# A change to a kernel

A Trainium2 kernel in Tile. Each change is traced through the code before it is run; then its result is given, and at the end why.

## The inputs

From the reference program:

~~~python
D_MODEL = 1024
BATCH = 1
SEQ = 2048
DEPTH = 1
GRID_W = 64
CTX_LEN = 256
N_MIXERS = 4
D_FF = 4 * D_MODEL
N_MOD = 6
EPS = 1e-6
CONV_W = 3
HG_HEAD_DIM = 128
HG_HEADS = D_MODEL // HG_HEAD_DIM
HG_CHUNK = 32
S5_GROUP = 16
S5_GROUPS = D_MODEL // S5_GROUP
S5_STATE = 64
S5_DT_MIN = 1e-3
S5_DT_MAX = 1e-1
NA_HEADS = 16
NA_HEAD_DIM = D_MODEL // NA_HEADS
NA_ROWS = 8
NA_COLS = 16
NA_STRIP = 2 * NA_COLS
kernel_name = 'hybrid_interleaved_dit_block'
_drawn_inputs = setup_inputs
def setup_inputs(seed: int = 0) -> dict:
    key = jax.random.key(seed)
    keys = iter(jax.random.split(key, 32))
    f32 = jnp.float32
    def normal(shape, std):
        return jax.random.normal(next(keys), shape, f32) * std
    n_a, n_b, n_c, n_d = (_layers_of(m) for m in range(N_MIXERS))
    d = D_MODEL
    lam_shape = (n_c, 2, S5_GROUPS, S5_STATE)
    return {
        'x': normal((BATCH, SEQ, d), 1.0),
        'c': normal((BATCH, d), 1.0),
        'ctx': normal((BATCH, CTX_LEN, d), 1.0),
        'c_ctx': normal((d,), 1.0),
        'ada_w': normal((DEPTH, d, N_MOD * d), 0.5 * d ** -0.5),
        'ada_b': normal((DEPTH, N_MOD * d), 0.02),
        'norm_gains': 1.0 + normal((DEPTH, 4, d), 0.02),
        'mlp_w_in': normal((DEPTH, d, D_FF), d ** -0.5),
        'mlp_w_out': normal((DEPTH, D_FF, d), D_FF ** -0.5),
        'sc_w_in': normal((n_a, d, 3 * d), d ** -0.5),
        'sc_conv': normal((n_a, CONV_W, d), CONV_W ** -0.5),
        'sc_w_out': normal((n_a, d, d), d ** -0.5),
        'hg_w_in': normal((n_b, d, 5 * d), d ** -0.5),
        'hg_lower_bound': normal((DEPTH, d), 0.1),
        'hg_norm': 1.0 + normal((n_b, d), 0.02),
        'hg_w_out': normal((n_b, d, d), d ** -0.5),
        's5_lam_re': -0.5 + normal(lam_shape, 0.01),
        's5_lam_im': math.pi * jnp.arange(S5_STATE, dtype=f32) + normal(lam_shape, 0.01),
        's5_log_dt': jax.random.uniform(next(keys), (n_c, 2, S5_GROUPS), f32,
                                        math.log(S5_DT_MIN), math.log(S5_DT_MAX)),
        's5_b_re': normal((n_c, S5_GROUPS, S5_STATE, S5_GROUP), (2 * S5_GROUP) ** -0.5),
        's5_b_im': normal((n_c, S5_GROUPS, S5_STATE, S5_GROUP), (2 * S5_GROUP) ** -0.5),
        's5_c_re': normal((n_c, 2, S5_GROUPS, S5_GROUP, S5_STATE), (2 * S5_STATE) ** -0.5),
        's5_c_im': normal((n_c, 2, S5_GROUPS, S5_GROUP, S5_STATE), (2 * S5_STATE) ** -0.5),
        's5_d': normal((n_c, d), 1.0),
        's5_w_glu': normal((n_c, d, 2 * d), d ** -0.5),
        'na_w_qkv': normal((n_d, d, 3 * d), d ** -0.5),
        'na_rpb': normal((n_d, NA_HEADS, 2 * NA_ROWS - 1, 2 * NA_COLS - 1), 0.1),
        'na_w_out': normal((n_d, d, d), d ** -0.5),
    }
def setup_inputs(seed=0):
    import zlib
    import numpy as np
    out = dict(_drawn_inputs(seed))
    spreads = {}
    factors = {'norm_gains': 3.828}
    for name, (base, spread) in spreads.items():
        noise = np.random.default_rng([zlib.crc32(name.encode()), seed]).standard_normal(out[name].shape)
        drawn = base * np.exp(spread * noise) if base else spread * noise
        out[name] = jnp.asarray(drawn.astype(out[name].dtype))
    for name, factor in factors.items():
        out[name] = (out[name] * factor).astype(out[name].dtype)
    return out
~~~

## The kernel

This version passes the check below.

~~~python
from contextlib import ExitStack
import numpy as _np
import concourse.bass as bass
import concourse.tile as tile
from concourse import mybir
from concourse._compat import with_exitstack
F32 = mybir.dt.float32
F32R = mybir.dt.float32r
AF = mybir.ActivationFunctionType
ALU = mybir.AluOpType
P = 128
D = 1024
SEQ = 2048
DFF = 4096
KT = D // P
TB = 512
NB = SEQ // TB
KP = KT // 2
NS = NB // 2
NCH = DFF // D
EPS = 1e-6
PRODUCTS = (("a", "11", "11"), ("b", "S1", "T1"), ("a", "S2", "T2"), ("c", "12", "21"), ("a", "S3", "T3"),
            ("b", "S4", "22"), ("a", "22", "T4"))
TARGETS = ((0, 0, True), (1, 1, True), (0, 1, True), (0, 0, False), (1, 1, False), (0, 1, False), (1, 0, True))
@with_exitstack
def conv_block_kernel(ctx: ExitStack, tc: tile.TileContext, xt, c, cols, ada, w_first, w_sci, w_sco, w_in, w_out,
                      out):
    nc = tc.nc
    const = ctx.enter_context(tc.tile_pool(name="const", bufs=1))
    work = ctx.enter_context(tc.tile_pool(name="work", bufs=2))
    psum = ctx.enter_context(tc.tile_pool(name="psum", bufs=1, space=bass.MemoryType.PSUM))
    dram = ctx.enter_context(tc.tile_pool(name="dram", bufs=1, space=bass.MemoryType.DRAM))
    bufs = {"ts": 41, "wf": 4, "wr": 7}
    def sbuf(shape, dtype, tag, n, name):
        return work.tile(shape, dtype, tag=tag, bufs=n, name=name)
    def pair(name, tag="ts", dtype=F32):
        return sbuf([P, 2, TB], dtype, tag, bufs[tag], name)
    open_pairs = {}
    def half(kind, name):
        t = open_pairs.pop(kind, None)
        if t is not None:
            return t[:, 1]
        t = open_pairs[kind] = pair(name)
        return t[:, 0]
    def tmp_tile(name):
        return half("tmp", name)
    def stat_tile(name):
        return half("stat", name)
    def y_tiles(name):
        pairs = [pair(f"{name}_{i}") for i in range(KT // 2)]
        return [t[:, s] for t in pairs for s in range(2)]
    def load(src, name, tag="ts"):
        t = pair(name, tag)
        nc.sync.dma_start(t, src)
        return t
    def dram_pair(name):
        return dram.tile([P, 2, TB], F32, name=name)
    def halves(src, name, tag):
        hi, lo = pair(f"{name}_hi", tag, F32R), pair(f"{name}_lo", tag, F32R)
        split(hi, lo, src)
        return hi, lo
    def flat(t):
        return t.rearrange("p s n -> p (s n)")
    def acc_bank(name):
        return psum.tile([P, TB], F32, tag="acc", bufs=6, name=name)
    def tp_bank(name):
        return psum.tile([P, TB], F32, tag="tp", bufs=2, name=name)
    h_buf = [[dram_pair(f"hb{s}_{k}") for k in range(KT)] for s in range(NS)]
    r_buf = [dram_pair(f"rb{s}") for s in range(NS)]
    c_sb = flat(pair("c_sb"))
    nc.sync.dma_start(c_sb, bass.AP(tensor=c.tensor, offset=c.offset, ap=[[0, P], [1, D]]))
    xt0 = [load(xt[0, i], f"xt0_{i}") for i in range(KT // 2)]
    cols_sb = const.tile([P, 13, KT], F32, name="cols_sb")
    nc.sync.dma_start(cols_sb, cols)
    gain_sb, adab_sb, convw_sb = cols_sb[:, 0:4], cols_sb[:, 4:10], cols_sb[:, 10:13]
    onesf = const.tile([P, P], F32, name="onesf")
    nc.vector.memset(onesf, 1.0)
    zeros = tmp_tile("zeros")
    nc.vector.memset(zeros, 0.0)
    ones = const.tile([P, P], F32R, name="ones")
    nc.vector.tensor_copy(ones, onesf)
    silu = flat(pair("silu"))
    nc.scalar.activation(silu, c_sb, AF.Sigmoid)
    nc.vector.tensor_mul(silu, silu, c_sb)
    root_warm = const.tile([P, 1], F32, name="root_warm")
    nc.scalar.activation(root_warm, silu[:, 0:1], AF.Abs_reciprocal_sqrt)
    sb1 = const.tile([P, 2, KT], F32, name="sb1")
    nc.vector.tensor_scalar(sb1, adab_sb[:, 1:5:3, :], 1.0, None, op0=ALU.add)
    mods = const.tile([P, 6, KT], F32, name="mods")
    sh1, sc1, G2, sh2, sc2, G5 = (mods[:, m] for m in range(6))
    ucarry = const.tile([P, KT, 3], F32, name="ucarry")
    warm = acc_bank("warm")
    for i in range(5):
        nc.tensor.matmul(warm, onesf, zeros, start=True, stop=True)
    def split(dst_hi, dst_lo, src, eng=nc.vector):
        nc.scalar.copy(dst_hi, src)
        eng.tensor_sub(dst_lo, src, dst_hi.bitcast(F32))
    def load_weights(src, name, n=D, eng=nc.vector):
        raw, hi, lo = flat(pair(f"{name}_raw", "wf")), *(flat(pair(f"{name}_{x}", "wr", F32R)) for x in ("hi", "lo"))
        nc.sync.dma_start(raw[:, :n], src)
        split(hi[:, :n], lo[:, :n], raw[:, :n], eng)
        return hi, lo
    def terms(lhs, rhs):
        (lh, ll), (rh, rl) = lhs, rhs
        return (lh, rh), (lh, rl), (ll, rh)
    def mm3(ps, lhs, rhs, first, last):
        for i, (l, r) in enumerate(terms(lhs, rhs)):
            nc.tensor.matmul(ps, l, r, start=first and i == 0, stop=last and i == 2)
    def project(w, a, ps, ts=slice(0, TB)):
        for k in range(len(a)):
            s = slice(k * P, (k + 1) * P)
            mm3(ps, (w[0][:, s], w[1][:, s]), (a[k][0][:, ts], a[k][1][:, ts]), k == 0, k == len(a) - 1)
    class RootMean:
        def __init__(self, name, n=TB, apart=0, eng=nc.vector):
            self.name, self.n, self.acc, self.eps = name, n, None, EPS * D / P
            self.left, self.apart, self.eng = apart, None, eng
        def add(self, src):
            self.left -= 1
            sq = stat_tile(f"{self.name}_sq")[:, :self.n]
            nc.scalar.activation(sq, src, AF.Square)
            if self.left == 0:
                self.apart = sq
            elif self.acc is None:
                self.acc = sq
            elif self.eps:
                nc.vector.scalar_tensor_tensor(self.acc, sq, self.eps, self.acc, op0=ALU.add, op1=ALU.add)
                self.eps = 0
            else:
                self.eng.tensor_add(self.acc, self.acc, sq)
        def rows(self):
            name, n = self.name, self.n
            ps = tp_bank(f"{name}_ps")[:, :n]
            t = pair(f"{name}_parts", "ts", F32R)
            hi, lo = t[:, 0], t[:, 1]
            split(hi, lo, self.acc)
            nc.tensor.matmul(ps, ones, hi, start=True, stop=False)
            nc.tensor.matmul(ps, ones, lo, start=False, stop=True)
            return self.rows_of(ps)
        def sums(self):
            ps = tp_bank(f"{self.name}_ps")[:, :self.n]
            nc.tensor.matmul(ps, onesf, self.acc, start=True, stop=False)
            nc.tensor.matmul(ps, onesf, self.apart, start=False, stop=True)
            return ps
        def rows_of(self, ps):
            name, n = self.name, self.n
            v, c = stat_tile(f"{name}_v")[:, :n], stat_tile(f"{name}_c")[:, :n]
            nc.scalar.activation(c, ps, AF.Abs_reciprocal_sqrt, scale=1.0 / D)
            nc.vector.scalar_tensor_tensor(v, ps, -0.5 / D, c, op0=ALU.mult, op1=ALU.mult)
            nc.vector.tensor_mul(v, v, c)
            r = half("row", f"{name}_r")[:, :n]
            self.last = nc.vector.scalar_tensor_tensor(r, v, 1.5, c, op0=ALU.add, op1=ALU.mult)
            return r
    def scaled(src, k, r, sc, name):
        v = tmp_tile(f"{name}_v")
        return v, nc.vector.scalar_tensor_tensor(v, src, sc[:, k:k + 1], r, op0=ALU.mult, op1=ALU.mult).ins
    def shifted(v, k, sh, name):
        t = pair(f"{name}_parts", "ts", F32R)
        hi, lo = t[:, 0], t[:, 1]
        nc.scalar.activation(hi, v, AF.Identity, bias=sh[:, k:k + 1])
        nc.vector.scalar_tensor_tensor(lo, v, sh[:, k:k + 1], hi.bitcast(F32), op0=ALU.add, op1=ALU.subtract)
        return hi, lo
    def modulated(src, k, r, sc, sh, name):
        return shifted(scaled(src, k, r, sc, name)[0], k, sh, name)
    def mod_sum(m, j, t):
        nc.sync.dma_start(t, ada[m, j])
        nc.vector.scalar_tensor_tensor(t, t, 1.0, silu, op0=ALU.mult, op1=ALU.mult, accum_out=mods[:, m, j:j + 1])
    def mod_tile(j):
        for m in range(2):
            mod_sum(m, j, flat(pair(f"ada{j}_{m}")))
        s = slice(j, j + 1)
        nc.vector.tensor_add(sh1[:, s], sh1[:, s], adab_sb[:, 0, s])
        nc.vector.scalar_tensor_tensor(sc1[:, s], sc1[:, s], sb1[:, 0, s], gain_sb[:, 0, s], op0=ALU.add, op1=ALU.mult)
    def mod_rest(m):
        for j in range(KT):
            mod_sum(m, j, flat(pair(f"adar{m}_{j}", "wf")))
            yield
        d = mods[:, m]
        if m == 3:
            nc.vector.tensor_add(d, d, adab_sb[:, 3])
        elif m == 4:
            nc.vector.tensor_add(d, d, sb1[:, 1])
            nc.vector.tensor_mul(d, d, gain_sb[:, 2])
        else:
            nc.vector.tensor_add(d, d, adab_sb[:, m])
            nc.vector.tensor_mul(d, d, gain_sb[:, 1 if m == 2 else 3])
        yield
    gated, parts = {}, {}
    def gate_split(q, j):
        t = pair(f"gs{q}_{j}", "ts", F32R)
        gh, gl = t[:, 0], t[:, 1]
        split(gh, gl, gated.pop((q, j)))
        parts[q, j] = gh, gl
    def gate(q, j, pc, pv, pb):
        cs = tmp_tile(f"cs{q}_{j}")
        nc.scalar.copy(cs, pc)
        n = TB + 3
        u = sbuf([P, n], F32, "cu", 2, f"u{q}_{j}")
        b = sbuf([P, n], F32, "cb", 2, f"b{q}_{j}")
        if q == 0:
            nc.vector.memset(u[:, 0:2], 0.0)
        else:
            nc.vector.tensor_copy(u[:, 0:2], ucarry[:, j, 0:2])
            nc.vector.tensor_copy(b[:, 0:1], ucarry[:, j, 2:3])
        nc.vector.tensor_mul(u[:, 2:2 + TB], cs, pv)
        nc.scalar.copy(b[:, 1:1 + TB], pb)
        lo, hi = (1 if q == 0 else 0), TB
        if q == NB - 1:
            nc.vector.memset(u[:, 2 + TB:3 + TB], 0.0)
            hi = TB + 1
        else:
            nc.vector.tensor_copy(ucarry[:, j, 0:2], u[:, TB:TB + 2])
            nc.vector.tensor_copy(ucarry[:, j, 2:3], b[:, TB:TB + 1])
        t = sbuf([P, n], F32, "ct", 1, f"t{q}_{j}")
        nc.vector.tensor_scalar(t[:, lo:hi], u[:, lo + 1:hi + 1], convw_sb[:, 1, j:j + 1], None, op0=ALU.mult)
        nc.vector.scalar_tensor_tensor(t[:, lo:hi], u[:, lo:hi], convw_sb[:, 0, j:j + 1], t[:, lo:hi],
                                       op0=ALU.mult, op1=ALU.add)
        nc.vector.scalar_tensor_tensor(t[:, lo:hi], u[:, lo + 2:hi + 2], convw_sb[:, 2, j:j + 1], t[:, lo:hi],
                                       op0=ALU.mult, op1=ALU.add)
        if q > 0:
            nc.vector.tensor_mul(gated[q - 1, j][:, TB - 1:TB], t[:, 0:1], b[:, 0:1])
            gate_split(q - 1, j)
        if j % 2 == 0:
            t2 = pair(f"g{q}_{j}")
            gated[q, j], gated[q, j + 1] = t2[:, 0], t2[:, 1]
        g = gated[q, j]
        nc.vector.tensor_mul(g[:, 0:hi - 1], t[:, 1:hi], b[:, 1:hi])
    def conv_in(q, a, js=range(KT)):
        for j in js:
            ps = []
            for m in range(3):
                w = load_weights(w_sci[j, m], f"wc{q}_{j}_{m}")
                ps.append(acc_bank(f"c{q}_{j}_{m}"))
                project(w, a, ps[m])
            for _ in range(3):
                next(background, None)
            gate(q, j, *ps)
    def conv_out(q):
        g = [parts.pop((q, k)) for k in range(KT)]
        y, ssy = y_tiles(f"y{q}"), RootMean(f"ry{q}")
        for j in range(KT):
            w = load_weights(w_sco[j], f"wo{q}_{j}")
            ps = acc_bank(f"y{q}_{j}_ps")
            project(w, g, ps)
            nc.scalar.copy(y[j], ps)
            ssy.add(y[j])
        r = ssy.rows()
        ssh = RootMean(f"rh{q}")
        for i in range(KT // 2):
            xr = load(xt[q, i], f"xr{q}_{i}")
            for s in range(2):
                j = 2 * i + s
                nc.vector.scalar_tensor_tensor(y[j], y[j], G2[:, j:j + 1], r, op0=ALU.mult, op1=ALU.mult)
                nc.vector.tensor_add(xr[:, s], y[j], xr[:, s])
                ssh.add(xr[:, s])
                nc.gpsimd.dma_start(h_buf[q // 2][j][:, q % 2], xr[:, s])
        nc.gpsimd.dma_start(r_buf[q // 2][:, q % 2], ssh.rows())
    def m_of(s):
        r = load(r_buf[s], f"r2_{s}")
        res = []
        for k in range(KT):
            v = load(h_buf[s][k], f"hm{s}_{k}")
            hi, lo = pair(f"m{s}_{k}_hi", "ts", F32R), pair(f"m{s}_{k}_lo", "ts", F32R)
            nc.vector.scalar_tensor_tensor(v, v, sc2[:, k:k + 1], r, op0=ALU.mult, op1=ALU.mult)
            nc.scalar.activation(hi, v, AF.Identity, bias=sh2[:, k:k + 1])
            nc.vector.scalar_tensor_tensor(lo, v, sh2[:, k:k + 1], hi.bitcast(F32), op0=ALU.add, op1=ALU.subtract)
            res.append((hi, lo))
        return res
    h_store = [[[[dram_pair(f"hs{s}_{ch}_{kp}_{i}") for i in range(7)] for kp in range(KP)] for ch in range(NCH)]
               for s in range(NS)]
    def features(y, name, to):
        y0, y2, y3 = y
        y1 = pair(f"{name}_y1")
        nc.vector.tensor_sub(y1[:, 0], y0[:, 1], y0[:, 0])
        nc.vector.tensor_sub(y2[:, 1], y3[:, 0], y0[:, 1])
        nc.vector.tensor_sub(y1[:, 1], y3[:, 0], y1[:, 0])
        nc.vector.tensor_sub(y3[:, 1], y2[:, 0], y1[:, 1])
        t = pair(f"{name}_11", "ts", F32R)
        split(t[:, 0], t[:, 1], y0[:, 0])
        tiles = [t]
        for i, x in enumerate((y1, y2, y3)):
            tiles += halves(x, f"{name}_{i}", "ts")
        for i, t in enumerate(tiles):
            nc.sync.dma_start(to[i], t.bitcast(F32))
    def hidden(s, ch, kp, m):
        name = f"{s}_{ch}_{kp}"
        w = []
        for h in range(2):
            raw = load(w_in[ch, kp, :, 2 * h:2 * h + 2], f"wi{name}_{h}", "wf")
            w.append(halves(raw, f"wi{name}_{h}", "wr"))
        e = [pair(f"e{name}_{i}") for i in range(3)]
        for i in range(2):
            for q in range(2):
                ps = acc_bank(f"hid{name}_{i}_{q}")
                for k in range(KT):
                    cs = slice(k % KP * P, (k % KP + 1) * P)
                    mm3(ps, tuple(t[:, i, cs] for t in w[k // KP]), tuple(t[:, q] for t in m[k]), k == 0, k == KT - 1)
                nc.scalar.activation(e[0][:, q] if i == 0 else e[1 + q][:, 0], ps, AF.Relu)
        for t in (e[0], e[1][:, 0], e[2][:, 0]):
            nc.scalar.activation(t, t, AF.Square)
        features(e, f"h{name}", h_store[s][ch][kp])
    def one(res, name, t):
        res[name] = t[:, 0], t[:, 1]
    def two(res, names, tiles):
        for i, n in enumerate(names):
            res[n] = tuple(t[:, i] for t in tiles)
    def load_hidden(s, ch):
        tiles = [[None] * 7 for _ in range(KP)]
        for group in ((0,), (1, 2), (3, 4), (5, 6)):
            for kp in range(KP):
                for i in group:
                    t = tiles[kp][i] = pair(f"h{kp}_{i}", "ts", F32R)
                    nc.gpsimd.dma_start(t, h_store[s][ch][kp][i].bitcast(F32R))
        sets = []
        for x in tiles:
            res = {}
            one(res, "11", x[0])
            for i, names in enumerate((("T1", "T2"), ("21", "T3"), ("22", "T4"))):
                two(res, names, x[1 + 2 * i:3 + 2 * i])
            sets.append(res)
        return sets
    def lone(src, name, tag):
        t = pair(name, tag, F32R)
        split(t[:, 0], t[:, 1], src)
        return t
    WEIGHTS = ("11",), ("S1", "S2"), ("12", "22"), ("S3", "S4")
    def weights(src, name, res):
        x0, xa = (pair(f"{name}_x{i}", "wf") for i in range(2))
        nc.sync.dma_start(x0, src[:, 0:2])
        nc.sync.dma_start(xa, src[:, 2:4])
        yield
        tiles = [lone(x0[:, 0], f"{name}_11", "wr")]
        one(res, "11", tiles[0])
        yield
        xs = pair(f"{name}_xs", "wf")
        nc.vector.tensor_add(xs[:, 0], x0[:, 1], xa[:, 1])
        nc.vector.tensor_sub(xs[:, 1], xs[:, 0], x0[:, 0])
        tiles += halves(xs, f"{name}_s12", "wr")
        two(res, WEIGHTS[1], tiles[1:3])
        yield
        nc.vector.tensor_sub(xs[:, 0], x0[:, 0], x0[:, 1])
        nc.vector.tensor_sub(xs[:, 1], xa[:, 0], xs[:, 1])
        tiles += halves(xa, f"{name}_a2", "wr")
        two(res, WEIGHTS[2], tiles[3:5])
        yield
        tiles += halves(xs, f"{name}_s34", "wr")
        two(res, WEIGHTS[3], tiles[5:7])
        yield
    def product(a, b, e, name, add, between):
        banks = {}
        for m, ((bank, an, bn), (i, j, first)) in enumerate(zip(PRODUCTS, TARGETS)):
            new = bank not in banks
            if new:
                banks[bank] = psum.tile([P, TB], F32, tag="acc", bufs=6, name=f"{name}_{bank}")
            ps = banks[bank]
            for kp in range(KP):
                cs = slice(kp * P, (kp + 1) * P)
                (lh, ll), (rh, rl) = a[an], b[kp][bn]
                for n, (l, r) in enumerate(((lh, rh), (lh, rl), (ll, rh))):
                    nc.tensor.matmul(ps, l[:, cs], r, start=new and kp == 0 and n == 0,
                                     stop=kp == KP - 1 and n == 2, skip_group_check=True)
            dst = e[1 + j][:, 0] if i and len(e) == 3 else e[i][:, j]
            with tc.high_priority():
                if first and not add:
                    nc.scalar.copy(dst, ps)
                else:
                    nc.vector.tensor_add(dst, ps, dst)
            between(m)
    class PairRootMean:
        def __init__(self, name):
            self.name, self.acc, self.eps = name, None, EPS * D / P
        def add(self, x):
            sq = pair(f"{self.name}_sq")
            nc.scalar.activation(sq, x, AF.Square)
            if self.acc is None:
                self.acc = sq
            elif self.eps:
                nc.vector.scalar_tensor_tensor(self.acc, sq, self.eps, self.acc, op0=ALU.add, op1=ALU.add)
                self.eps = 0
            else:
                nc.vector.tensor_add(self.acc, self.acc, sq)
        def rows(self):
            r, v = pair(f"{self.name}_r"), pair(f"{self.name}_v")
            hi, lo = halves(self.acc, self.name, "ts")
            for i in range(2):
                ps = tp_bank(f"{self.name}_ps{i}")
                nc.tensor.matmul(ps, ones, hi[:, i], start=True, stop=False)
                nc.tensor.matmul(ps, ones, lo[:, i], start=False, stop=True)
                nc.scalar.activation(r[:, i], ps, AF.Abs_reciprocal_sqrt, scale=1.0 / D)
                nc.vector.scalar_tensor_tensor(v[:, i], ps, -0.5 / D, r[:, i], op0=ALU.mult, op1=ALU.mult)
                nc.vector.tensor_mul(v[:, i], v[:, i], r[:, i])
                nc.vector.scalar_tensor_tensor(r[:, i], v[:, i], 1.5, r[:, i], op0=ALU.add, op1=ALU.mult)
            return r
    f_buf = [dram_pair(f"fb{k}") for k in range(KT)]
    def finish(s, f, ss):
        r = ss.rows()
        for k in range(KT):
            h = load(h_buf[s][k], f"hr{s}_{k}")
            t = f[k] if s else load(f_buf[k], f"fr{k}")
            nc.vector.scalar_tensor_tensor(t, t, G5[:, k:k + 1], r, op0=ALU.mult, op1=ALU.mult)
            nc.vector.tensor_add(h, t, h)
            nc.sync.dma_start(out[s, k], h)
            yield
    def x_rows(q):
        ss = RootMean(f"rx{q}")
        for i in range(KT // 2):
            t = load(xt[q, i], f"xs{q}_{i}")
            for h in range(2):
                ss.add(t[:, h])
        return ss.rows()
    def a_of(q, r):
        res = []
        for i in range(KT // 2):
            t = load(xt[q, i], f"xt{q}_{i}")
            for h in range(2):
                k = 2 * i + h
                res.append(modulated(t[:, h], k, r, sc1, sh1, f"a{q}_{k}"))
        return res
    later = {}
    background = (s for m in (2, 3, 4, 5) for s in mod_rest(m))
    ps, ss = tp_bank("rx0_ps"), RootMean("rx0")
    for i in range(KT // 2):
        sq = [stat_tile(f"rx0_{i}_{h}") for h in range(2)]
        nc.scalar.activation(sq[0], xt0[i][:, 0], AF.Square)
        if i < KT // 2 - 1:
            nc.scalar.activation(sq[1], xt0[i][:, 1], AF.Square)
        else:
            nc.vector.tensor_mul(sq[1], xt0[i][:, 1], xt0[i][:, 1])
        nc.vector.scalar_tensor_tensor(sq[0], sq[1], ss.eps * 2 / KT, sq[0], op0=ALU.add, op1=ALU.add)
        nc.tensor.matmul(ps, onesf, sq[0], start=i == 0, stop=i == KT // 2 - 1)
    r = ss.rows_of(ps)
    a, ps, first = [], [acc_bank(f"c0_{i}") for i in range(6)], None
    for k in range(KT):
        with tc.issue_after(first) if k else ExitStack():
            mod_tile(k)
        v, ins = scaled(xt0[k // 2][:, k % 2], k, r, sc1, f"a0_{k}")
        first = first or ins
        a.append(shifted(v, k, sh1, f"a0_{k}"))
        w = load_weights(w_first[k], f"w0_{k}", 6 * P, nc.gpsimd)
        for t in range(3):
            for i in range(6):
                s = slice(i * P, (i + 1) * P)
                l, m = terms((w[0][:, s], w[1][:, s]), a[k])[t]
                nc.tensor.matmul(ps[i], l, m, start=k == 0 and t == 0, stop=k == KT - 1 and t == 2)
    for j in range(2):
        gate(0, j, *ps[3 * j:3 * j + 3])
    conv_in(0, a, range(2, 5))
    r = x_rows(1)
    conv_in(0, a, range(5, 7))
    a1 = a_of(1, r)
    conv_in(0, a, range(7, 8))
    for q in range(1, NB):
        a = a1
        conv_in(q, a, range(4))
        if q < NB - 1:
            r = x_rows(q + 1)
        conv_in(q, a, range(4, 8))
        if q < NB - 1:
            a1 = a_of(q + 1, r)
        else:
            for j in range(KT):
                gate_split(q, j)
            later["m"] = m_of(0)
        for _ in background:
            pass
        conv_out(q - 1)
    conv_out(NB - 1)
    def run_makers(makers, i, then):
        def between(m):
            if m == 1 and then:
                then()
            if m in (1, 3, 5, 6):
                next(makers[i + 1], None)
            if m == 5:
                next(makers[i + 2], None)
        return between
    rest = iter(())
    for s in range(NS):
        for ch in range(NCH):
            for kp in range(KP):
                if s and (ch, kp) == (0, 2):
                    rest = finish(0, f, ss)
                hidden(s, ch, kp, later["m"])
                if (ch, kp) > (1, 0):
                    next(rest, None)
        for _ in rest:
            pass
        units = [(ch, jp) for ch in range(NCH) for jp in range(KP)]
        ws = [{} for _ in units]
        makers = [weights(w_out[jp, ch], f"wf{s}_{ch}_{jp}", w) for (ch, jp), w in zip(units, ws)] + [iter(())] * 2
        for _ in range(5):
            next(makers[0])
        next(makers[1])
        later["h"] = load_hidden(s, 0)
        f, ss = [pair(f"f{s}_{j}") for j in range(KT)], PairRootMean(f"rf{s}")
        def fetch():
            if ch < NCH - 1:
                later["h"] = load_hidden(s, ch + 1)
            elif s < NS - 1:
                later["m"] = m_of(s + 1)
        for i, (ch, jp) in enumerate(units):
            h = later["h"]
            js = jp, jp + KP
            e = [f[j] for j in js]
            product(ws[i], h, e, f"f{s}_{ch}_{jp}", ch > 0, run_makers(makers, i, fetch if jp == KP - 1 else None))
            if ch == NCH - 1:
                for j in js:
                    ss.add(f[j])
                    if s == 0:
                        nc.sync.dma_start(f_buf[j], f[j])
    for _ in finish(NS - 1, f, ss):
        pass
_INS = ["xt", "c", "cols", "ada", "w_first", "w_sci", "w_sco", "w_in", "w_out"]
def _layout(i):
    sci = i["sc_w_in"][0].reshape(KT, P, 3, KT, P)[:, :, [1, 2, 0]]
    return {
        "xt": i["x"][0].T.reshape(KT // 2, 2, P, NB, TB).transpose(3, 0, 2, 1, 4),
        "c": i["c"],
        "cols": _np.concatenate([i["norm_gains"][0], i["ada_b"][0].reshape(6, D), i["sc_conv"][0]])
                   .reshape(13, KT, P).transpose(2, 0, 1),
        "ada": i["ada_w"][0].T.reshape(6, KT, P, D),
        "w_first": sci[:, :, :, :2].transpose(0, 1, 3, 2, 4).reshape(KT, P, 6 * P),
        "w_sci": sci.transpose(3, 2, 1, 0, 4).reshape(KT, 3, P, D),
        "w_sco": i["sc_w_out"][0].reshape(KT, P, KT, P).transpose(2, 1, 0, 3).reshape(KT, P, D),
        "w_in": i["mlp_w_in"][0].reshape(2, KP, P, NCH, 2, KP, P).transpose(3, 5, 2, 0, 4, 1, 6)
                 .reshape(NCH, KP, P, 4, TB),
        "w_out": i["mlp_w_out"][0].reshape(NCH, 2, KP, P, 2, KP, P).transpose(5, 0, 3, 1, 4, 2, 6)
                  .reshape(KP, NCH, P, 4, TB),
    }
def kernel(**inputs):
    import concourse.bacc as _bacc
    import concourse.tile as _tile
    from concourse.bass_utils import run_bass_kernel_spmd as _run
    nc = _bacc.Bacc("TRN2", target_bir_lowering=False, num_devices=1, dynamic_dma_scratch_size=1024)
    laid = _layout({k: _np.asarray(v) for k, v in inputs.items()
                    if k in ("x", "c", "ada_w", "ada_b", "norm_gains", "mlp_w_in", "mlp_w_out", "sc_w_in", "sc_conv",
                             "sc_w_out")})
    arrays, args = {}, []
    for name in _INS:
        a = _np.ascontiguousarray(laid[name])
        arrays[f"in_{name}_dram"] = a
        args.append(nc.dram_tensor(f"in_{name}_dram", a.shape, F32, kind="ExternalInput").ap())
    args.append(nc.dram_tensor("out_0_dram", (NS, KT, P, 2, TB), F32, kind="ExternalOutput").ap())
    with _tile.TileContext(nc, schedule_with_timeline_sim=True) as tc:
        conv_block_kernel(tc, *args)
    r = _run(nc, [arrays], core_ids=[0])
    y = _np.asarray(r.results[0]["out_0_dram"])
    return y.transpose(0, 3, 4, 1, 2).reshape(1, SEQ, D)
~~~

## The check

Each version is built for the chip and then run in the instruction-level simulator with its race detector on. The run must end, and the outputs must be finite and agree with the reference within bounds. A version can fail by a data race, a semaphore race, a deadlock, NaN or inf, wrong values, a read of memory that it has not written, or a refusal by the build. The simulator fills memory that was never written with NaN and refuses most reads of bytes that still belong to an earlier tile. Tile gives a tile its slot at its first write; tiles of one tag take their slots in the order in which the code first writes them, while other ready work may be reordered; a deadlock over slots is found when the kernel is built.

## Change 1, to the kernel above

~~~diff
--- before.py
+++ after.py
@@ -30,7 +30,7 @@
     work = ctx.enter_context(tc.tile_pool(name="work", bufs=2))
     psum = ctx.enter_context(tc.tile_pool(name="psum", bufs=1, space=bass.MemoryType.PSUM))
     dram = ctx.enter_context(tc.tile_pool(name="dram", bufs=1, space=bass.MemoryType.DRAM))
-    bufs = {"ts": 41, "wf": 4, "wr": 7}
+    bufs = {"ts": 37, "x": 4, "wf": 4, "wr": 7}
     def sbuf(shape, dtype, tag, n, name):
         return work.tile(shape, dtype, tag=tag, bufs=n, name=name)
     def pair(name, tag="ts", dtype=F32):
@@ -69,7 +69,7 @@
     r_buf = [dram_pair(f"rb{s}") for s in range(NS)]
     c_sb = flat(pair("c_sb"))
     nc.sync.dma_start(c_sb, bass.AP(tensor=c.tensor, offset=c.offset, ap=[[0, P], [1, D]]))
-    xt0 = [load(xt[0, i], f"xt0_{i}") for i in range(KT // 2)]
+    xt0 = [load(xt[0, i], f"xt0_{i}", "x") for i in range(KT // 2)]
     cols_sb = const.tile([P, 13, KT], F32, name="cols_sb")
     nc.sync.dma_start(cols_sb, cols)
     gain_sb, adab_sb, convw_sb = cols_sb[:, 0:4], cols_sb[:, 4:10], cols_sb[:, 10:13]
@@ -234,42 +234,55 @@
             for _ in range(3):
                 next(background, None)
             gate(q, j, *ps)
-    def conv_out(q):
+    def conv_out(q, beside=iter(()), every=1):
         g = [parts.pop((q, k)) for k in range(KT)]
         y, ssy = y_tiles(f"y{q}"), RootMean(f"ry{q}")
         for j in range(KT):
             w = load_weights(w_sco[j], f"wo{q}_{j}")
             ps = acc_bank(f"y{q}_{j}_ps")
             project(w, g, ps)
-            nc.scalar.copy(y[j], ps)
+            with tc.high_priority():
+                nc.scalar.copy(y[j], ps)
             ssy.add(y[j])
+            if j % every == every - 1:
+                next(beside, None)
+        return residual(q, y, ssy)
+    def residual(q, y, ssy):
         r = ssy.rows()
+        yield
         ssh = RootMean(f"rh{q}")
         for i in range(KT // 2):
-            xr = load(xt[q, i], f"xr{q}_{i}")
+            xr = load(xt[q, i], f"xr{q}_{i}", "x")
             for s in range(2):
                 j = 2 * i + s
                 nc.vector.scalar_tensor_tensor(y[j], y[j], G2[:, j:j + 1], r, op0=ALU.mult, op1=ALU.mult)
                 nc.vector.tensor_add(xr[:, s], y[j], xr[:, s])
                 ssh.add(xr[:, s])
                 nc.gpsimd.dma_start(h_buf[q // 2][j][:, q % 2], xr[:, s])
+            yield
         nc.gpsimd.dma_start(r_buf[q // 2][:, q % 2], ssh.rows())
-    def m_of(s):
+    def m_of(s, res):
         r = load(r_buf[s], f"r2_{s}")
-        res = []
+        late = None
         for k in range(KT):
-            v = load(h_buf[s][k], f"hm{s}_{k}")
+            v = load(h_buf[s][k], f"hm{s}_{k}", "x")
             hi, lo = pair(f"m{s}_{k}_hi", "ts", F32R), pair(f"m{s}_{k}_lo", "ts", F32R)
             nc.vector.scalar_tensor_tensor(v, v, sc2[:, k:k + 1], r, op0=ALU.mult, op1=ALU.mult)
             nc.scalar.activation(hi, v, AF.Identity, bias=sh2[:, k:k + 1])
-            nc.vector.scalar_tensor_tensor(lo, v, sh2[:, k:k + 1], hi.bitcast(F32), op0=ALU.add, op1=ALU.subtract)
+            if late:
+                low_part(*late)
+            late = lo, v, k, hi
             res.append((hi, lo))
-        return res
+            if k == KT - 1:
+                low_part(*late)
+            yield
+    def low_part(lo, v, k, hi):
+        nc.vector.scalar_tensor_tensor(lo, v, sh2[:, k:k + 1], hi.bitcast(F32), op0=ALU.add, op1=ALU.subtract)
     h_store = [[[[dram_pair(f"hs{s}_{ch}_{kp}_{i}") for i in range(7)] for kp in range(KP)] for ch in range(NCH)]
                for s in range(NS)]
     def features(y, name, to):
         y0, y2, y3 = y
-        y1 = pair(f"{name}_y1")
+        y1 = pair(f"{name}_y1", "x")
         nc.vector.tensor_sub(y1[:, 0], y0[:, 1], y0[:, 0])
         nc.vector.tensor_sub(y2[:, 1], y3[:, 0], y0[:, 1])
         nc.vector.tensor_sub(y1[:, 1], y3[:, 0], y1[:, 0])
@@ -303,21 +316,20 @@
     def two(res, names, tiles):
         for i, n in enumerate(names):
             res[n] = tuple(t[:, i] for t in tiles)
-    def load_hidden(s, ch):
-        tiles = [[None] * 7 for _ in range(KP)]
-        for group in ((0,), (1, 2), (3, 4), (5, 6)):
+    def load_hidden(s, ch, sets):
+        sets += [{} for _ in range(KP)]
+        for group, names in (((0,), "11"), ((1, 2), ("T1", "T2")), ((3, 4), ("21", "T3")), ((5, 6), ("22", "T4"))):
             for kp in range(KP):
+                tiles = []
                 for i in group:
-                    t = tiles[kp][i] = pair(f"h{kp}_{i}", "ts", F32R)
+                    t = pair(f"h{kp}_{i}", "ts", F32R)
                     nc.gpsimd.dma_start(t, h_store[s][ch][kp][i].bitcast(F32R))
-        sets = []
-        for x in tiles:
-            res = {}
-            one(res, "11", x[0])
-            for i, names in enumerate((("T1", "T2"), ("21", "T3"), ("22", "T4"))):
-                two(res, names, x[1 + 2 * i:3 + 2 * i])
-            sets.append(res)
-        return sets
+                    tiles.append(t)
+                if len(group) == 1:
+                    one(sets[kp], names, tiles[0])
+                else:
+                    two(sets[kp], names, tiles)
+            yield
     def lone(src, name, tag):
         t = pair(name, tag, F32R)
         split(t[:, 0], t[:, 1], src)
@@ -369,7 +381,7 @@
         def __init__(self, name):
             self.name, self.acc, self.eps = name, None, EPS * D / P
         def add(self, x):
-            sq = pair(f"{self.name}_sq")
+            sq = pair(f"{self.name}_sq", "x")
             nc.scalar.activation(sq, x, AF.Square)
             if self.acc is None:
                 self.acc = sq
@@ -390,12 +402,43 @@
                 nc.vector.tensor_mul(v[:, i], v[:, i], r[:, i])
                 nc.vector.scalar_tensor_tensor(r[:, i], v[:, i], 1.5, r[:, i], op0=ALU.add, op1=ALU.mult)
             return r
+    def last(f, js, ss):
+        s, ts = NS - 1, 5
+        h = [load(h_buf[s][k], f"hl_{k}") for k in range(KT)]
+        parts = [ss.acc] + [pair(f"sl_{j}", "x") for j in js]
+        r, v = pair("rl_r"), pair("rl_v")
+        gain = [pair(f"gl_{k}") for k in range(ts, KT)]
+        order = [k for k in range(KT) if k not in js] + list(js)
+        shared, own = order[:KT - ts], order[KT - ts:]
+        for i in range(2):
+            for j, t in zip(js, parts[1:]):
+                nc.scalar.activation(t[:, i], f[j][:, i], AF.Square)
+            ps = tp_bank(f"rl_ps{i}")
+            for n, t in enumerate(parts):
+                nc.tensor.matmul(ps, onesf, t[:, i], start=n == 0, stop=n == len(parts) - 1)
+            nc.scalar.activation(r[:, i], ps, AF.Abs_reciprocal_sqrt, scale=1.0 / D)
+            nc.vector.scalar_tensor_tensor(v[:, i], ps, -0.5 / D, r[:, i], op0=ALU.mult, op1=ALU.mult)
+            nc.vector.tensor_mul(v[:, i], v[:, i], r[:, i])
+            nc.vector.scalar_tensor_tensor(r[:, i], v[:, i], 1.5, r[:, i], op0=ALU.add, op1=ALU.mult)
+        for t, k in zip(gain, shared):
+            nc.scalar.activation(t, f[k], AF.Identity, scale=G5[:, k:k + 1])
+        with tc.manual_schedule(engines={mybir.EngineType.DVE, mybir.EngineType.Pool}):
+            for i in range(2):
+                for t, k in zip(gain, shared):
+                    nc.gpsimd.tensor_mul(t[:, i], t[:, i], r[:, i])
+                    nc.gpsimd.tensor_add(h[k][:, i], t[:, i], h[k][:, i])
+                    nc.scalar.dma_start(out[s, k, :, i], h[k][:, i])
+                for k in own:
+                    nc.vector.scalar_tensor_tensor(f[k][:, i], f[k][:, i], G5[:, k:k + 1], r[:, i], op0=ALU.mult,
+                                                   op1=ALU.mult)
+                    nc.vector.tensor_add(h[k][:, i], f[k][:, i], h[k][:, i])
+                    nc.sync.dma_start(out[s, k, :, i], h[k][:, i])
     f_buf = [dram_pair(f"fb{k}") for k in range(KT)]
     def finish(s, f, ss):
         r = ss.rows()
         for k in range(KT):
-            h = load(h_buf[s][k], f"hr{s}_{k}")
-            t = f[k] if s else load(f_buf[k], f"fr{k}")
+            h = load(h_buf[s][k], f"hr{s}_{k}", "x")
+            t = f[k] if s else load(f_buf[k], f"fr{k}", "x")
             nc.vector.scalar_tensor_tensor(t, t, G5[:, k:k + 1], r, op0=ALU.mult, op1=ALU.mult)
             nc.vector.tensor_add(h, t, h)
             nc.sync.dma_start(out[s, k], h)
@@ -403,18 +446,28 @@
     def x_rows(q):
         ss = RootMean(f"rx{q}")
         for i in range(KT // 2):
-            t = load(xt[q, i], f"xs{q}_{i}")
+            t = load(xt[q, i], f"xs{q}_{i}", "x")
             for h in range(2):
                 ss.add(t[:, h])
         return ss.rows()
     def a_of(q, r):
         res = []
         for i in range(KT // 2):
-            t = load(xt[q, i], f"xt{q}_{i}")
+            t = load(xt[q, i], f"xt{q}_{i}", "x")
             for h in range(2):
                 k = 2 * i + h
                 res.append(modulated(t[:, h], k, r, sc1, sh1, f"a{q}_{k}"))
         return res
+    def alternate(*its):
+        its = list(its)
+        while its:
+            it = its.pop(0)
+            try:
+                next(it)
+            except StopIteration:
+                continue
+            its.append(it)
+            yield
     later = {}
     background = (s for m in (2, 3, 4, 5) for s in mod_rest(m))
     ps, ss = tp_bank("rx0_ps"), RootMean("rx0")
@@ -459,13 +512,21 @@
         else:
             for j in range(KT):
                 gate_split(q, j)
-            later["m"] = m_of(0)
         for _ in background:
             pass
-        conv_out(q - 1)
-    conv_out(NB - 1)
-    def run_makers(makers, i, then):
+        if q < NB - 1:
+            for _ in conv_out(q - 1):
+                pass
+    later["m"] = []
+    beside = m_of(0, later["m"])
+    rest = conv_out(NB - 2, beside, 2)
+    rest = conv_out(NB - 1, alternate(beside, rest))
+    for _ in beside:
+        pass
+    def run_makers(makers, i, then, loading):
         def between(m):
+            if m in (0, 1):
+                next(loading, None)
             if m == 1 and then:
                 then()
             if m in (1, 3, 5, 6):
@@ -473,14 +534,13 @@
             if m == 5:
                 next(makers[i + 2], None)
         return between
-    rest = iter(())
     for s in range(NS):
         for ch in range(NCH):
             for kp in range(KP):
                 if s and (ch, kp) == (0, 2):
                     rest = finish(0, f, ss)
                 hidden(s, ch, kp, later["m"])
-                if (ch, kp) > (1, 0):
+                if (ch, kp) > (0, 0):
                     next(rest, None)
         for _ in rest:
             pass
@@ -490,25 +550,34 @@
         for _ in range(5):
             next(makers[0])
         next(makers[1])
-        later["h"] = load_hidden(s, 0)
+        later["h"] = []
+        loading = load_hidden(s, 0, later["h"])
+        next(loading)
+        next(loading)
         f, ss = [pair(f"f{s}_{j}") for j in range(KT)], PairRootMean(f"rf{s}")
         def fetch():
             if ch < NCH - 1:
-                later["h"] = load_hidden(s, ch + 1)
+                later["h"] = []
+                for _ in load_hidden(s, ch + 1, later["h"]):
+                    pass
             elif s < NS - 1:
-                later["m"] = m_of(s + 1)
+                later["m"] = []
+                for _ in m_of(s + 1, later["m"]):
+                    pass
         for i, (ch, jp) in enumerate(units):
             h = later["h"]
             js = jp, jp + KP
             e = [f[j] for j in js]
-            product(ws[i], h, e, f"f{s}_{ch}_{jp}", ch > 0, run_makers(makers, i, fetch if jp == KP - 1 else None))
+            product(ws[i], h, e, f"f{s}_{ch}_{jp}", ch > 0, run_makers(makers, i, fetch if jp == KP - 1 else None, loading))
             if ch == NCH - 1:
                 for j in js:
-                    ss.add(f[j])
                     if s == 0:
+                        ss.add(f[j])
                         nc.sync.dma_start(f_buf[j], f[j])
-    for _ in finish(NS - 1, f, ss):
-        pass
+                    elif jp < KP - 1:
+                        ss.add(f[j])
+                if s and jp == KP - 1:
+                    last(f, js, ss)
 _INS = ["xt", "c", "cols", "ada", "w_first", "w_sci", "w_sco", "w_in", "w_out"]
 def _layout(i):
     sci = i["sc_w_in"][0].reshape(KT, P, 3, KT, P)[:, :, [1, 2, 0]]
~~~

### Trace

1. The hunks in diff order.
- `bufs`: "ts" goes from 41 to 37 and a new tag "x" has 4; the total number of pair slots is unchanged.
- `xt0`, `xr`, `xs`, `xt`, `hm`, `y1`, `sq` of `PairRootMean`, `hr` and `fr` move to "x".
- `conv_out` now takes a generator `beside` and returns the generator `residual`, which holds the old second half.
- `m_of` becomes a generator that fills `res`, with `low_part` delayed by one k.
- `load_hidden` becomes a generator over four groups.
- `last` is new: it replaces the final `finish`, using Pool, DVE and two DMA queues.
- `alternate` is new and steps generators in turn.
- The driver: `m_of(0)` runs beside the last two `conv_out` calls, and `rest` carries the residual into the hidden loop.
- `run_makers` takes `loading`; `fetch` drains the new generators; the last unit calls `last`.

2. Tag "x" at the start. `xt0` takes all four slots and is read by the statistics and by `scaled` up to k = 7. The next "x" writers are the `xs1_*` loads of `x_rows(1)`, written after those reads in the code. No read of `xt0` comes later, so the slots return. This closes.

3. `m_of(0)`: does anything it reads lack a writer? It loads `r_buf[0]` and `h_buf[0][k]`. Their halves come from q = 0 and q = 1 through `h_buf[q // 2][j][:, q % 2]`. The loop runs `for _ in conv_out(q - 1): pass` at q = 1 and q = 2 (`if q < NB - 1`, NB = 4), so residuals 0 and 1 are fully drained before `m_of(0)` starts. This closes.

4. The delayed `low_part`: at k it emits the low part of k - 1, and at k = 7 also its own. `hi`, `v` and `lo` are kept in `late`. All eight are emitted before the eighth yield, so `res` is complete after eight steps. Two `hm` tiles live at once, out of four "x" slots.

5. The interleaved driver, run by hand with KT = 8. `rest = conv_out(NB - 2, beside, 2)` is q = 2. The test `j % every == every - 1` holds at j = 1, 3, 5, 7, so `beside` takes four steps, k = 0..3. The call returns `residual(2, ...)`, not yet started.
Next comes `rest = conv_out(NB - 1, alternate(beside, rest))`, with every = 1, so `next(beside, None)` runs eight times on the alternator. Each trip of `alternate` advances one generator and yields:
- steps 1, 3, 5, 7: `m_of` k = 4, 5, 6, 7;
- step 2: residual(2) runs `ssy.rows()` and yields;
- step 4: residual(2) does i = 0;
- step 6: i = 1;
- step 8: i = 2.

6. Does residual(2) finish? It has one yield after `rows` and one after each of i = 0..3, then the final `nc.gpsimd.dma_start(r_buf[q // 2][:, q % 2], ssh.rows())`, which needs a sixth advance. It received four. Still unexecuted are i = 3, that is j = 6 and 7, and the store of the row statistics.

7. Does anything else advance it? The name `rest` now refers to `residual(3, ...)`. The alternator was only an argument of `conv_out`, and `residual(q, y, ssy)` does not keep it. `for _ in beside: pass` advances the outer `beside`, which is `m_of(0)`, not the alternator. In the hidden loop `next(rest, None)` and `for _ in rest` drain residual(3) and, from s = 1, (0, 2) on, `finish(0, f, ss)`, never residual(2). So the remainder of residual(2) is never emitted.

8. The bytes left unwritten, with q = 2: `h_buf[1][6][:, 0]`, `h_buf[1][7][:, 0]` and `r_buf[1][:, 0]`. The other halves, index 1, come from residual(3), which gets 15 steps in the hidden loop of s = 0 and a drain. Each of these DRAM tiles therefore has a first write; only half of its bytes is written. Each `dram_pair` is a DRAM tile of its own, and no other tile supplied these bytes.

9. The reader. In `fetch` at s = 0, ch = 3, `m_of(s + 1, later["m"])` runs `load(r_buf[1], "r2_1")` over the whole pair. Half 0 of `r` is memory never written, which the simulator fills with NaN. If that load were let through, `scalar_tensor_tensor(v, v, sc2[:, k:k + 1], r, ...)` would multiply every k of that half by NaN, so all eight `m` tiles of s = 1 would have NaN in half 0. `hidden(1, ...)` and the output would follow. No schedule supplies the missing store.

10. Could the build stop first on slots? At step 7 of the alternation "ts" holds about: `gs3` 8, y2 2 (after i = 0 and 1), y3 4, m 16, `r2_0` 1, which is 31. The row pair, the accumulators of `ry3` and `rh2` and a rolling square pair add about 4. That is 35 of 37, and y2 tiles of the dropped part have no later accessor, so they free. In the product phase `f` 8 plus h 28 is 36 of 37, and the next set waits on h tiles that earlier products release: `fetch` comes after m = 1, when the four "11" tiles are already used. In the hidden loop m 16, e 3 and features 7 make 26. No cycle shows.

11. `load_hidden` in steps: two steps before the units give "11", "T1" and "T2". `between(0)` and `between(1)` give the other two groups, ahead of PRODUCTS 3 ("21") and 5 ("22"). Sets are extended in place, so `h` sees the names. This closes.

12. `finish(0, f, ss)` is called at s = 1, (0, 2), before `f` and `ss` are rebound, so its arguments are those of s = 0. Its accumulator keeps one "x" slot meanwhile, leaving three for `y1`, `hr` and `fr`. This closes.

13. `last`: js = (3, 7); shared = 0, 1, 2; own = 4, 5, 6, 3, 7. "x" holds `ss.acc` and two `sl` tiles, within four. The Pool operands are all SBUF tiles; the Trainium skill bars GPSIMD from PSUM only, and `ps` is read by ScalarE and VectorE. `out[s, k, :, i]` is stored once for each k and i. It also loads `h_buf[1][6]` and `h_buf[1][7]`, the half-written tiles of step 8.

14. Weighing. The dropped tail of residual(2) is certain, since it is settled by plain counting of generator steps (four of six). Its bytes are unwritten DRAM read by an ordinary DMA, the load of `r2_1`. The root is a missing write; the symptom by the simulator's NaN fill is NaN on the way. Class G is the near alternative, as the read is of memory never written. A slot deadlock at build is the smaller risk. The forecast is NaN.

Verdict before the run: it produces NaN or inf (chance of passing: 4 in 100).

### Result

The version produced NaN or inf.

~~~text
NonfiniteError: rb1_83 has 65536 nan elements, 50%
~~~

## Trying a fix

Steps 6 to 9 found this fault. `rb1_83` is evidently `r_buf[1]`: 128 × 2 × 512 = 131072 elements, of which half 0, the 65536 reported, awaits the store that residual(2) never reaches. Keeping and draining the alternator supplies it, together with i = 3.

~~~diff
--- before.py
+++ after.py
@@ -521,6 +521,7 @@
     beside = m_of(0, later["m"])
     rest = conv_out(NB - 2, beside, 2)
-    rest = conv_out(NB - 1, alternate(beside, rest))
-    for _ in beside:
+    mixed = alternate(beside, rest)
+    rest = conv_out(NB - 1, mixed)
+    for _ in mixed:
         pass
     def run_makers(makers, i, then, loading):
~~~

After eight alternator steps, the drain finds `m_of(0)` exhausted and gives residual(2) its fifth and sixth advances: i = 3, then the row store. residual(3) stays in `rest` for the hidden loop. The new tail needs one "x" load and a few "ts" tiles while `gs3` tiles drain, so about 35 of 37 slots suffice. The remaining risk is a fault in the late `last`, whose manual schedule the NaN may have hidden; passing is likely. Chance of passing: 88 in 100.

The patched version passed the check.

The run confirms that the drain supplies the missing stores and that slots, races and values pass the check; the patched version was not run on a chip. The patch cures the fault and keeps the interleaving. The last two advances of `residual(2, ...)`, which the failing version never made, are now emitted together before the hidden loop. That residual could instead be kept under its own name and drained at the same place.

## Why change 1 failed

The deciding rule is that of Python generators: code after a `yield` emits nothing until the generator is advanced again, and a generator that nothing still in use refers to cannot be advanced; a reference inside another live generator, as `mixed` holds `residual(2, ...)` in the patch, is enough. It comes from the language and from the counts in the code. Before the change, one call of `conv_out` emitted all its stores. A chip would be harmed too: no instruction writes those bytes, so leftover DRAM contents would enter the arithmetic.

The trace in hindsight. Steps 6 and 7 decided it, with the advances that were missing and the lack of a name that could supply them. Step 8 named the exact half tile. The recounts in steps 5 and 13 hold: the split k = 0..3 and 4..7, and shared 0, 1, 2. Step 10 used an estimate for its last slots, "add about 4". The first result settles its doubt for the failing version, since the build produced a program that ran. The patched version, which keeps the same tags and slot counts, closes the remaining doubts about slots and `last`, in the simulator only.

To carry over. When straight-line stores become a generator advanced beside other work, count its yields against the advances it receives, and check that some name still reaches it and drains it after its variable is rebound.
